# A change to a kernel

A Trainium2 kernel in raw Bass. Each change is traced through the code before it is run; then its result is given, and at the end why.

## The inputs

From the reference program:

~~~python
D_MODEL = 1024
BATCH = 1
SEQ = 512
DEPTH = 1
N_MEM = 256
XATTN_HEADS = 4
XATTN_HEAD_DIM = D_MODEL // XATTN_HEADS
D_FF = 2816
GLA_HEADS = 4
GLA_DK = 64
GLA_DV = 128
GLA_KEY_W = GLA_HEADS * GLA_DK
GLA_VAL_W = GLA_HEADS * GLA_DV
GATE_RANK = 16
GATE_TAU = 16.0
CHUNK = 64
CONV_W = 512
CONV_K = 3
D_MIX = GLA_VAL_W + CONV_W
EPS = 1e-6
IN_SPLITS = (GLA_KEY_W, GLA_KEY_W, GLA_VAL_W, GLA_VAL_W, GATE_RANK, GATE_RANK,
             CONV_W, CONV_W, CONV_W)
D_IN = sum(IN_SPLITS)
DEPTH_2 = 2
N_MIXERS = 2
N_META = 16
N_HEADS = 16
QK_NOPE_DIM = 64
QK_ROPE_DIM = 32
QK_HEAD_DIM = QK_NOPE_DIM + QK_ROPE_DIM
V_HEAD_DIM = 64
Q_LORA_RANK = 384
KV_LORA_RANK = 256
ROPE_THETA = 10000.0
Q_BLOCK = 128
POOL_WINDOWS = (2, 4, 8, 16)
N_POOL_GROUPS = len(POOL_WINDOWS)
POOL_GROUP_DIM = D_MODEL // N_POOL_GROUPS
CONV_WIDTH = 3
NORM_EPS = 1e-6
N_MLA_LAYERS = len(range(0, DEPTH_2, N_MIXERS))
N_POOL_LAYERS = DEPTH_2 - N_MLA_LAYERS
_drawn_inputs = setup_inputs
def setup_inputs(seed=0):
    out = dict(first_inputs(seed))
    for name, value in second_inputs(seed + 1).items():
        if name != "x":
            out[name + "_2"] = value
    return out
def setup_inputs(seed=0):
    import zlib
    import numpy as np
    out = dict(_drawn_inputs(seed))
    spreads = {}
    factors = {'ffn1_norm': 3.031,
     'gla_norm': 5.481,
     'conv_b': 3.444,
     'xattn_norm': 8.0,
     'mem_norm': 7.861,
     'ffn2_norm': 5.431,
     'ffn_conv_b_2': 5.291}
    for name, (base, spread) in spreads.items():
        noise = np.random.default_rng([zlib.crc32(name.encode()), seed]).standard_normal(out[name].shape)
        drawn = base * np.exp(spread * noise) if base else spread * noise
        out[name] = __import__('jax').numpy.asarray(drawn.astype(out[name].dtype))
    for name, factor in factors.items():
        out[name] = (out[name] * factor).astype(out[name].dtype)
    return out
~~~

## The kernel

This version passes the check below. Parts that the changes do not touch are left out, as marked.

~~~python
from contextlib import ExitStack
import numpy as np
import concourse.bass as bass
from concourse import mybir
F32 = mybir.dt.float32
F32R = mybir.dt.float32r
U32 = mybir.dt.uint32
ALU = mybir.AluOpType
ACT = mybir.ActivationFunctionType
AX = mybir.AxisListType
P = 128
D = 1024
# ... lines 13 to 32 left out
MH, NOPE, ROPE, VD = 16, 64, 32, 64
# ... lines 34 to 95 left out
    def wait(self, eng, key):
        eng.wait_ge(self.sem, self.order[key])
# ... lines 98 to 121 left out
def program(nc, ctx, A, out):
# ... lines 123 to 305 left out
    unit_read = sem("unit_read")
# ... lines 307 to 349 left out
    job_read = Signal(sem("job_read"))
# ... lines 351 to 432 left out
    for p in range(MH // 2):
# ... lines 434 to 463 left out
    O_OUT = PHASE["mla"] + 6 + 3 * MH // 4
# ... lines 465 to 497 left out
    def slot_free(act, n):
# ... lines 499 to 518 left out
        elif O_OUT + 5 <= n < O_OUT + KD:
            pe_m.wait(act, ("s", MH - 1, 1))
# ... lines 521 to 1634 left out
    def pe_mixer(pe):
        n = PHASE["mix"]
        H, L = (lambda k: hi(k, 1)), (lambda k: lo(k, 1))
        def unit(j, ready=None, wait=True):
            pe_unit(pe, n + j, 0, FLAT[n + j], H, L, outs_of((n + j) % 4, 1), ready, wait=wait)
        unit(0, lambda k: pe.wait_ge(x_lo, KD * D_MIX + k + 1))
# ... lines 1641 to 1646 left out
        unit(1)
        unit(2)
# ... lines 1649 to 1654 left out
        unit(3)
        unit(4)
# ... lines 1657 to 1672 left out
        for j in range(4):
            unit(9 + j, wait=False)
# ... lines 1675 to 1680 left out
        for j in range(4):
            for jj in range(2 if j < 4 else 0):
                unit(13 + 2 * j + jj)
# ... lines 1684 to 1718 left out
        def output(h, beside=None):
# ... lines 1720 to 1723 left out
            for t in range(4):
# ... lines 1725 to 1734 left out
                if t < 3 and beside:
                    tiles(beside[0], [beside[1] + t])
# ... lines 1737 to 1743 left out
        unit(21)
# ... lines 1745 to 1845 left out
    def act_mixer(act):
# ... lines 1847 to 1922 left out
        act_out_units(act, n + W_OUT, S_XAT, beside=lambda m: act_memory(act, m))
    def act_out_units(act, n, s, d=None, gain=None, beside=None):
        for m in range(KD):
# ... lines 1926 to 1930 left out
            if beside:
                beside(m)
    def dve_out_units(dve, n, s, d=None, gain=None, beside=None):
        for m in range(KD):
# ... lines 1935 to 1939 left out
            if beside:
                beside(m)
    def dve_mixer(dve, link):
# ... lines 1943 to 2104 left out
        dve_out_units(dve, n + W_OUT, S_XAT, beside=lambda m: dve_memory(dve, link, m))
# ... lines 2106 to 2123 left out
    def pe_xat(pe):
# ... lines 2125 to 2175 left out
        def beside(x):
# ... lines 2177 to 2183 left out
        def query(j):
            def ready(k):
                if j == 0:
                    pe.wait_ge(x_lo, KD * D_XAT + k + 1)
                if j >= 2 and k == KD // 2:
                    beside(2 * (j - 2))
# ... lines 2190 to 2195 left out
            if j >= 2:
                beside(2 * (j - 2) + 1)
# ... lines 2198 to 2353 left out
        turned_low(14)
        turned_low(15)
        lower(3)
        dve_out_units(dve, n + KD, S_FFN2, D_FFN2, G_FFN2)
    def fin_gain(m):
        return fin_g[:, m:m + 1] if static(m) else fin_g[:, bass.ds(m, 1)]
    def act_fin_split(act, m, j):
        if static(m) and m == 0:
            act.wait_ge(cols_ready, 4)
            nc.scalar.activation(XHI[:, :, 0:META], meta_t[:, :, :], ACT.Copy).then_inc(meta_hi, 1)
        nc.scalar.activation(XHI[:, m, META:S2], xt(m, 1), ACT.Identity, scale=fin_gain(m)).then_inc(x_hi, 1)
        act_square(act, S_FIN, m, j, xt(m, 1), S1)
    def dve_fin_split(dve, m, j):
        if static(m) and m == 0:
            dve.wait_ge(meta_hi, 1)
            nc.vector.tensor_tensor(XLO[:, :, 0:META], meta_t[:, :, :], XHI[:, :, 0:META].bitcast(F32),
                                    ALU.subtract).then_inc(meta_lo, 1)
        dve.wait_ge(x_hi, m + (KD * D_MLA + 1))
        nc.vector.scalar_tensor_tensor(XLO[:, m, META:S2], xt(m, 1), fin_gain(m), XHI[:, m, META:S2].bitcast(F32), ALU.mult,
                                       ALU.subtract).then_inc(x_lo, 1)
        dve_acc(dve, S_FIN, m, j, S1)
    def act_fin(act):
        for k in range(KD):
            if k == KD // 2:
                hi_to(act, PHASE["mla"] + 2)
            act.wait_ge(acc_done, KD * S_MLA + k - 1)
            nc.scalar.activation(sq[:, k % 2, 0:S1], xt(k, 1), ACT.Square, scale=G_FIN(k)).then_inc(sq_done, 1)
        hi_to(act, PHASE["mla"] + 3)
        act.wait_ge(norm_ms, S_MLA + 1)
        act_rsqrt(act, sd[:, 0:S2], ms[:, 0:S2]).then_inc(norm_sd, 2)
    def dve_fin(dve, link):
        dve.wait_ge(norm_sum, len([x for x in range(S_FIN + 1) if x not in PE_SUMMED]))
        fin_sum = PS[(PHASE["mla"] + 2) % 4][:, 0, :]
        nc.vector.tensor_scalar(fin_ms, fin_sum, 1.0 / D, EPS, ALU.mult, ALU.add).then_inc(norm_ms, 1)
        link(nc.vector.memset(ms[:, 0:META], EPS))
        nc.vector.tensor_copy(acc[:, 0:META], meta_sq[:, :])
        dve.wait_ge(norm_ms, S_FIN + 1)
        link(nc.vector.tensor_scalar(ms[:, META:S2], fin_ms, EPS, None, ALU.mult))
        for k in range(KD):
            dve.wait_ge(sq_done, KD * S_MLA + k + 1)
            to = acc[:, META:S2]
            if k == 0:
                nc.vector.tensor_copy(to, sq[:, 0, 0:S1]).then_inc(acc_done, 1)
            else:
                dve.wait_ge(acc_done, KD * S_MLA + k)
                nc.vector.tensor_tensor(to, to, sq[:, k % 2, 0:S1], ALU.add).then_inc(acc_done, 1)
        dve.wait_ge(norm_sum, len([x for x in range(S_MLA + 1) if x not in PE_SUMMED]))
        nc.vector.scalar_tensor_tensor(two(ms[:, 0:S2]), psv((PHASE["mla"] + 3) % 4, 2), 1.0 / D, two(ms[:, 0:S2]), ALU.mult,
                                       ALU.add).then_inc(norm_ms, 1)
        dve.wait_ge(norm_sd, S_MLA + 1)
        newton(link, rn[:, 0:S2], ms[:, 0:S2], rt[:, 0:S2], sd[:, 0:S2])
    FIN_X_AT = {14: 0, 24: 1, 34: 2, 44: 3, 54: 4, 64: 5, 70: 6, 74: 7}
    def dve_fin_x(dve, link, x):
        if x == 4:
            dve.wait_ge(fin_sd, 1)
            newton(link, fin_rn[:, :], fin_ms, rt[:, 0:S1], fin_rn[:, :])
        if x in FIN_X_AT:
            k = FIN_X_AT[x]
            link(nc.vector.scalar_tensor_tensor(xt(k, 1), xt(k, 1), G_FIN(k), fin_rn[:, :], ALU.mult, ALU.mult))
    ITEMS = (4, 2, 1, 3, 0)
    KEYS = {j: META + P * j for j in range(5)}
    QROW = {j: max(META + P * (j - 1), 0) for j in range(5)}
    OFF = {}
    for j in ITEMS:
        OFF[j] = sum((i + 1) * P for i in ITEMS[:ITEMS.index(j)])
    WIDE = PS[0][:, :, :].rearrange("p b c -> p (b c)")
    TURN = PS[2][:, :, :].rearrange("p b c -> p (b c)")
    PLACE = {4: WIDE[:, 0:528], 2: WIDE[:, 528:800], 1: WIDE[:, 800:944], 3: PS[1][:, 0, 0:400], 0: PS[1][:, 0, 400:416]}
    GROUPS = ((4, 2, 1), (3, 0))
    NI = len(ITEMS)
    PAIRS = MH // 2
    SEQ = [(2 * p + a, j) for p in range(PAIRS) for j in ITEMS for a in range(2)]
    def group_of(j):
        return 0 if j in GROUPS[0] else 1
    class Job:
        def __init__(self, unit, kind, at, last):
            self.unit, self.kind, self.at, self.last = unit, kind, at, last
    def kv_jobs(t):
        at = [("k", (a, c)) for a in range(2) for c in range(2)] + [("v", (0, 1)), ("v", (2, 3)), ("v", (4,))]
        return [Job(3 * t + 1, kind, (t,) + x if kind == "k" else (t, x), i == len(at) - 1) for i, (kind, x) in enumerate(at)]
# ... lines 2434 to 2445 stand in the diff
                JOB_AT[i - N_AHEAD].append(job)
    JOBS = FIRST_JOBS + PRE_JOBS[:N_AHEAD] + [job for x in range(len(SEQ)) for job in JOB_AT[x]]
    job_summed.declare(*[(j.kind, j.at) for j in JOBS if not j.last])
    job_read.declare(*[(j.kind, j.at) for j in JOBS if not j.last])
    JOB_BANKS = [(2, 0), (2, 1), (0, 0), (0, 1), (1, 0), (1, 1), (2, 0), (2, 1), (3, 0), (3, 1), (1, 1),
                 (3, 0), (3, 1), (1, 1), (3, 0)]
    LATE_BANK, VALUE_BANK = (1, 1), (3, 1)
    KEY_BANK = 8
    def bank_at(at):
        if at < len(JOB_BANKS):
            return JOB_BANKS[at]
        job = JOBS[at]
        return VALUE_BANK if job.kind == "k" and job.at[2] == 0 else LATE_BANK
    def job_bank(job):
        pair, c = bank_at(JOBS.index(job))
        return PS[pair][:, c, :]
    def job_ahead(job):
        at = JOBS.index(job)
        same = [i for i in range(at) if bank_at(i) == bank_at(at)]
        return JOBS[same[-1]] if same else None
    def job_wait(eng, job, n, signal, unit_signal):
        if job.last:
            eng.wait_ge(unit_signal, n + job.unit + 1)
        else:
            signal.wait(eng, (job.kind, job.at))
    SCORES_AT = {4: (2, 0), 6: (2, 1), 7: (3, 0), 9: (3, 1)}
    def scores_at(x):
        if x % (2 * NI) not in SCORES_AT:
            return None
        d, g = SCORES_AT[x % (2 * NI)]
        h = 2 * (x // (2 * NI)) + d
        return (h, g) if h < MH else None
    def pe_mla_order():
        o = [("s", h, g) for h in range(2) for g in range(2)]
        for x in range(len(SEQ)):
            o.append(("t", x))
            if scores_at(x):
                o.append(("s",) + scores_at(x))
            if x % 2 == 0 and x:
                o.append(("pv", x // 2 - 1))
        return o + [("pv", len(SEQ) // 2 - 1)]
    PROBS_AT = {0: ((1, 1),), 1: ((1, 3),), 2: ((1, 0),), 5: ((2, 4),), 6: ((2, 2), (2, 1)), 7: ((2, 3),),
                8: ((2, 0), (3, 4)), 9: ((3, 2),)}
    PROBS_FIRST = ((0, 4), (0, 2), (0, 1), (0, 3), (0, 0), (1, 4))
    def probs_at(x):
        return ([(1, 2)] if x == 0 else []) + [(2 * (x // (2 * NI)) + d, j) for d, j in PROBS_AT.get(x % (2 * NI), ()) if 2 * (x // (2 * NI)) + d < MH]
    def evac_at(x):
        p, i = x // (2 * NI), x % (2 * NI)
        if i == 5:
            return (p, 1)
        if i == 2 and p:
            return (p - 1, 0)
        return None
    def act_mla_order():
        o = [("p",) + at for at in PROBS_FIRST]
        for x in range(len(SEQ)):
            o.append(("tc", x))
            o += [("p",) + at for at in probs_at(x)]
            if evac_at(x):
                o.append(("oh",) + evac_at(x))
        return o + [("oh", PAIRS - 1, 0)]
    MAXIMA_AT = {0: (1, 1), 5: (2, 0), 7: (2, 1), 8: (3, 0)}
    def maxima_at(x):
        if x % (2 * NI) not in MAXIMA_AT:
            return None
        d, g = MAXIMA_AT[x % (2 * NI)]
        h = 2 * (x // (2 * NI)) + d
        return (h, g) if h < MH else None
    SCALED_AT = {6: ((2, 4), (2, 2)), 7: ((2, 1),), 8: ((2, 3),), 9: ((2, 0), (3, 4)), 0: ((1, 2),), 1: ((1, 1),),
                 2: ((1, 3),), 3: ((1, 0),)}
    def scaled_at(x):
        return [(2 * (x // (2 * NI)) + d, j) for d, j in SCALED_AT.get(x % (2 * NI), ()) if 2 * (x // (2 * NI)) + d < MH]
    def dve_mla_order():
        o = [("max", 0, j) for j in GROUPS[0] + GROUPS[1]] + [("pn", 0, j) for j in (4, 2, 1, 3)]
        o += [("max", 1, j) for j in GROUPS[0]] + [("pn", 0, 0), ("pn", 1, 4)]
        for x in range(len(SEQ)):
            if maxima_at(x):
                h, g = maxima_at(x)
                o += [("max", h, j) for j in GROUPS[g]]
            o += [("pn",) + at for at in scaled_at(x)]
# ... lines 2526 to 2541 left out
    def pe_mla(pe):
# ... lines 2543 to 2576 left out
        for job in FIRST_JOBS[:2]:
# ... lines 2578 to 2583 left out
        for i, job in enumerate(FIRST_JOBS[2:], 2):
# ... lines 2585 to 2589 left out
        for job in PRE_JOBS[:N_AHEAD]:
# ... lines 2591 to 2593 left out
        job_wait(pe, FIRST_JOBS[7], n, job_read, unit_read)
        for x in range(len(SEQ)):
# ... lines 2596 to 2602 left out
            if x in EARLY_OUT:
                pe_mla_out(pe, n + 3 * MH // 4, *EARLY_OUT[x])
        pe_values(pe, n, len(SEQ) // 2 - 1)
        n += 3 * MH // 4
        act_m.wait(pe, ("p", MH - 1, GROUPS[1][-1]))
# ... lines 2608 to 2619 left out
                dve_h.wait(pe, ("aa", KD - 1))
                pe_h.inc(nc.tensor.matmul(PS[SUM_PAIR][:, 0, 0:CW], ones, acc[:, 0:CW], start=True, stop=True), "sa")
        for j in range(1, KD):
            if j > 3:
                pe.wait_ge(unit_read, n + j - 2)
            pe_out_half(pe, n, j, 1, sum_a if j == 1 else None).then_inc(unit_summed, 1)
    def pe_out_half(pe, n, j, c, ready=None, ks=None):
        return pe_unit(pe, n + j, 0, FLAT[n + j], lambda k: hi(k, 2), lambda k: lo(k, 2), outs_of(out_pair(j), 2)[c:c + 1],
                       ready, signal=False, wait=False, ks=ks)
    SUM_PAIR = 2
    def pe_skewed(pe, n):
        def half(j, c, ready):
            return pe_unit(pe, n + j, 0, FLAT[n + j], lambda k: hi(k, 2), lambda k: lo(k, 2),
                           outs_of((n + j) % 4, 2)[c:c + 1], ready, signal=c == 1, wait=False)
        def sums():
            pe.wait_ge(acc_done, KD * (S_MLAP + 1))
            nc.tensor.matmul(PS[SUM_PAIR][:, 1, 0:CW], ones, acc[:, CW:S2], start=True, stop=True).then_inc(norm_sum, 1)
            dve_h.wait(pe, ("ah", KD - 1))
            pe_h.inc(nc.tensor.matmul(PS[SUM_PAIR][:, 0, 0:CW], ones, acc[:, 0:CW], start=True, stop=True), "sha")
        def first_a(k):
            if k == 3:
                sums()
            dve_h.wait(pe, ("la", k))
        act_h.wait(pe, ("ma", KD - 1))
        half(0, 0, first_a)
        half(1, 0, None)
        half(2, 0, None)
        dve_h.wait(pe, "msha")
        half(3, 0, None)
        pe.wait_ge(unit_read, n)
        half(0, 1, lambda k: pe.wait_ge(x_lo, KD * D_CF0 + k + 1))
        half(1, 1, None)
        def sum_b(k):
            if k == 4:
                pe.wait_ge(acc_done, KD * (S_CF0 + 1))
                nc.tensor.matmul(PS[SUM_PAIR][:, 1, 0:CW], ones, acc[:, CW:S2], start=True, stop=True).then_inc(norm_sum, 1)
        half(2, 1, sum_b)
        pe.wait_ge(norm_ms, S_CF0 + 1)
        half(3, 1, None)
    EARLY_OUT = {x: (j, ks) for x, j, ks in (
        (len(SEQ) - 9, 0, range(0, 1)), (len(SEQ) - 8, 0, range(1, 2)), (len(SEQ) - 7, 0, range(2, 3)),
        (len(SEQ) - 6, 0, range(3, 4)), (len(SEQ) - 5, 0, range(4, 5)), (len(SEQ) - 4, 0, range(5, 6)),
        (len(SEQ) - 3, 0, range(6, 7)))}
    def out_pair(j):
        return (0, 1, 3)[j % 3]
    def pe_mla_out(pe, n, j, ks):
        if ks[0] == 0 and j == 0:
            act_m.wait(pe, ("p", MH - 1, GROUPS[0][-1]))
            dve_m.wait(pe, ("ol", PAIRS - 3, 0))
        if j == 0 and ks[0] == KD - 2:
            dve_m.wait(pe, ("ol", PAIRS - 2, 0))
        pe_unit(pe, n + j, 0, FLAT[n + j], lambda k: hi(k, 2), lambda k: lo(k, 2), outs_of(out_pair(j), 2),
                signal=ks[-1] == KD - 1, wait=ks[0] == 0, ks=ks)
    def pe_job(pe, n, job):
        ahead = job_ahead(job)
        if ahead:
            job_wait(pe, ahead, n, job_read, unit_read)
        if job.kind == "k" and job.at[0] and job.at[2] == 0:
            dve_m.wait(pe, ("ol", 2 * job.at[0] - 2, 1))
        m = n + job.unit
        pe.wait_ge(lo_done, 2 * (m + 1))
        s, bank = m % SPLIT, job_bank(job)
        if job.kind == "v":
            for i, j in enumerate(job.at[1]):
                for k in range(2):
                    c0 = (2 + k) * 2 * P
                    wh, wl = w_hi[:, s, c0:c0 + 2 * P], w_lo[:, s, c0:c0 + 2 * P]
                    for w, x, st, sp_ in ((wh, ckv_hi, k == 0, False), (wl, ckv_hi, False, False), (wh, ckv_lo, False, k == 1)):
                        ins = nc.tensor.matmul(bank[:, i * 256:(i + 1) * 256], x[:, k, j * P:(j + 1) * P], w, start=st, stop=sp_)
        else:
            _, a, c = job.at
            x_hi_, x_lo_, kt = (cq_hi, cq_lo, 3) if job.kind == "q" else (ckv_hi, ckv_lo, 2)
            for k in range(kt):
                c0 = (2 * k + a) * P
                wh, wl = w_hi[:, s, c0:c0 + P], w_lo[:, s, c0:c0 + P]
                for w, x, st, sp_ in ((wh, x_hi_, k == 0, False), (wh, x_lo_, False, False), (wl, x_hi_, False, k == kt - 1)):
                    ins = nc.tensor.matmul(bank[:, 0:CW], w, x[:, k, c * CW:(c + 1) * CW], start=st, stop=sp_)
        if job.last:
            ins.then_inc(unit_summed, 1)
        else:
            job_summed.inc(ins, (job.kind, job.at))
    def pe_scores(pe, n, h, g):
        if g == 0:
            pe.wait_ge(unit_read, n + q_jobs(h // 2)[0].unit + 1)
            job_read.wait(pe, ("k", (h // 4, 1, 1)))
        if h:
            for j in GROUPS[g]:
                act_m.wait(pe, ("p", h - 1, j))
        def product(j, c0, c1, start, stop):
            q, k = q4[:, h % 4, QROW[j]:QROW[j] + P], k8[:, h % 8, c0:c1]
            return nc.tensor.matmul(PLACE[j][:, c0:c1], q, k, start=start, stop=stop)
        if g == 0:
            product(4, 0, 512, True, True)
            product(4, 512, 528, True, False)
            product(2, 0, KEYS[2], False, False)
            ins = product(1, 0, KEYS[1], False, True)
        else:
            product(3, 0, KEYS[3], True, False)
            ins = product(0, 0, KEYS[0], False, True)
        pe_m.inc(ins, ("s", h, g))
    def turn_at(x):
        h, j = SEQ[x]
        at = 512 * (h % 2) if j < 4 else 0
        return TURN[:, at:at + (j + 1) * P]
    def pe_turn(pe, x):
        h, j = SEQ[x]
        dve_m.wait(pe, ("pn", h, j))
        if x and (j == 4 or (j == 2 and h % 2 == 0)):
            act_m.wait(pe, ("tc", x - 1))
        elif x >= 2:
            act_m.wait(pe, ("tc", x - 2))
        for i in range(j + 1):
            k0 = OFF[j] + i * P
            ins = nc.tensor.transpose(turn_at(x)[:, i * P:(i + 1) * P], pr[:, h % 2, k0:k0 + P], ident)
        pe_m.inc(ins, ("t", x))
    def pe_values(pe, n, y):
        p, j = y // NI, ITEMS[y % NI]
        if p == 0 and j == 4:
            job_wait(pe, PRE_JOBS[1], n, job_read, unit_read)
        if p == 0 and j == 2:
            job_wait(pe, PRE_JOBS[3], n, job_read, unit_read)
        if p and j == 4:
            dve_m.wait(pe, ("ol", p - 1, 1))
            if p % 2 and p // 2 + 1 < MH // 4:
                job_read.wait(pe, ("k", (p // 2 + 1, 1, 0)))
        if p and j == 2:
            dve_m.wait(pe, ("ol", p - 1, 0))
        if j == 4 and p % 2 == 0:
            pe.wait_ge(unit_read, n + kv_jobs(p // 2)[0].unit + 1)
        act_m.wait(pe, ("tc", 2 * y + 1))
        nq = META if j == 0 else P
        for i in range(j + 1):
            for a in range(2):
                h, p0 = 2 * p + a, VD * a
                dst = PS[3][p0:p0 + VD, 1, 0:P] if j == 4 else PS[3][p0:p0 + VD, 0, QROW[j]:QROW[j] + nq]
                ins = nc.tensor.matmul(dst, v4[:, h // 4 % 2, i, h % 4 * VD:(h % 4 + 1) * VD], pt[:, (2 * y + a) % 4, i, 0:nq],
                                       start=(i == 0), stop=(i == j))
        pe_m.inc(ins, ("pv", y))
    def prob(h, j):
        return pr[:, h % 2, OFF[j]:OFF[j] + KEYS[j]]
    def evacuated(part):
        return (slice(0, 400), PS[3][:, 0, 0:400]) if part == 0 else (slice(400, S2), PS[3][:, 1, 0:P])
    HI_AT = {5: 4, 9: 5}
    HELD_AT = {73: 2, 74: 3, 76: 4, 77: 5, 79: 6}
    A_HALF, B_HALF = slice(0, CW), slice(CW, S2)
    SQ_B = [sq[:, 0, A_HALF], sq[:, 1, A_HALF], sq[:, 0, B_HALF], sq[:, 1, B_HALF], g_act[:, A_HALF], g_act[:, B_HALF],
            hid[:, A_HALF], hid[:, B_HALF]]
    pe_h.declare(*[("oa", j) for j in range(1, KD)], "sa", "sha")
    act_h.declare(("qa", 0), *[(a, j) for j in range(1, KD) for a in ("qa", "ma")], "sda",
                  *[(a, k) for k in range(KD) for a in ("ha", "qh")], "sdha")
    dve_h.declare(*[("aa", j) for j in range(KD)], "msa",
                  *[(a, k - d) for k in range(KD + 2) for a, d in (("ps", 0), ("la", 1), ("pa", 0), ("ah", 2)) if 0 <= k - d < KD],
                  "msha")
    def act_mla(act):
        n = PHASE["mla"]
        hi_to(act, n + 4)
        for t in range(5):
            if t in (1, 3):
                hi_to(act, n + 5 + t // 2)
            act.wait_ge(unit_read, n + t + 1)
            h, _, g, _, _ = latent(t)
            act_m.inc(nc.scalar.activation(h, cq[:, t % 3, :], ACT.Identity, scale=g), ("chi", t))
            if t >= 2:
                dve_m.wait(act, ("cacc", t - 2))
            act_m.inc(nc.scalar.activation(sq[:, t % 2, 0:S2], cq[:, t % 3, :], ACT.Square), ("csq", t))
        dve_m.wait(act, "qms")
        act_m.inc(act_rsqrt(act, sd[:, 0:S2], ms[:, 0:S2]), "qsd")
# ... lines 2787 to 2817 left out
        for x in range(len(SEQ)):
            t, i = x // (4 * NI), x % (4 * NI)
            if i in HI_AT:
                hi_to(act, n + min(3 * t + HI_AT[i], 3 * MH // 4 + 1))
# ... lines 2822 to 2824 left out
            for b, at in enumerate(probs_at(x)):
                if b == 1 and i == 18:
                    hi_to(act, n + min(3 * t + 6, 3 * MH // 4 + 1))
                probs(*at)
            if i == 19:
                hi_to(act, n + min(3 * t + 6, 3 * MH // 4 + 1))
# ... lines 2831 to 2888 left out
    def dve_mla(dve, link):
# ... lines 2890 to 2924 left out
        for job in FIRST_JOBS:
# ... lines 2926 to 2954 left out
        for x in range(len(SEQ)):
            beside = JOB_AT[x - 1] if x else ()
            jobs_first = x % (2 * NI) == 0
            if jobs_first:
                for job in beside:
# ... lines 2960 to 2962 left out
            if not jobs_first:
                for job in beside:
# ... lines 2965 to 3045 left out
    def dve_job(dve, n, job):
# ... lines 3047 to 3066 left out
        else:
            job_read.inc(r[-1], (job.kind, job.at))
# ... lines 3069 to 3715 left out
~~~

## The check

Each version is built for the chip and then run in the instruction-level simulator with its race detector on. The run must end, and the outputs must be finite and agree with the reference within bounds. A version can fail by a data race, a semaphore race, a deadlock, NaN or inf, wrong values, a read of memory that it has not written, or a refusal by the build. The simulator fills memory that was never written with NaN and refuses most reads of bytes that still belong to an earlier tile. The race detector takes semaphore waits and drains, with what follows from them, as order. Queue order serves between TensorE's matmuls and transposes, except in the row-tile case below; on another engine it does not order a compute instruction's write after an earlier compute instruction's read, whatever the distance. It also counts as data races, when nothing orders them, two engines on one PSUM bank and 32-partition quadrant, reads included; two matmuls from different row tiles of one tiling mode into one bank and quadrant; and two Pool instructions in which different Q7 cores both read or both write the same 16 partitions, the cores being counted from each operand's start partition. A wait on an engine's compute instruction covers its earlier compute instructions. Most reads of SBUF or PSUM bytes last written under another tensor's name are refused, padding included.

## Change 1, to the kernel above

~~~diff
--- before.py
+++ after.py
@@ -2434,12 +2434,13 @@
     def q_jobs(p):
         return [Job(3 * (p // 2) + 2 * (p % 2), "q", (p, a, c), a == 1 and c == 1) for a in range(2) for c in range(2)]
     FIRST_JOBS = q_jobs(0) + kv_jobs(0)
+    LAST_SLOTS = (0, 1, 4, 5)
     JOB_SLOTS = (0, 1, 2, 3, 4, 5, 6, 7, 8, 9, 10, 11, 14, 16, 18)
     PRE_JOBS, N_AHEAD = q_jobs(1), 2
     JOB_AT = {x: [] for x in range(len(SEQ))}
     for t in range(MH // 4):
         beside = q_jobs(2 * t + 1) + (q_jobs(2 * t + 2) + kv_jobs(t + 1) if t + 1 < MH // 4 else [])
-        for i, job in zip(JOB_SLOTS, beside):
+        for i, job in zip(JOB_SLOTS if t + 1 < MH // 4 else LAST_SLOTS, beside):
             if t or i >= len(PRE_JOBS):
                 JOB_AT[4 * NI * t + i].append(job)
             elif i >= N_AHEAD:
~~~

### Trace

1. The diff has one hunk. It adds `LAST_SLOTS = (0, 1, 4, 5)` and zips `beside` with it when `t + 1 < MH // 4` is false. The edit moves entries of `JOB_AT`, hence where jobs are issued on PE and read on DVE. No tile, shape or signal name is new. The signals concerned are `unit_summed`, `unit_read`, `job_summed`, `job_read`, and the `("s", h, g)` increments in `pe_m`.

2. Sizes. MH = 16, so MH // 4 = 4 and t runs 0..3. NI = 5, PAIRS = 8 and `len(SEQ)` = 80. For t = 0..2 the list `beside` has 4 + 4 + 7 = 15 jobs against the 15 entries of `JOB_SLOTS`, so nothing changes there. For t = 3 it is `q_jobs(7)`, four jobs, against four slots, so none is dropped.

3. Places for t = 3, with base 4*NI*3 = 60. Before: x = 60, 61, 62, 63. After: (7,0,0) at 60, (7,0,1) at 61, (7,1,0) at 64, (7,1,1) at 65. The unit is 3*(7//2) + 2*(7%2) = 9 + 2 = 11, and `last` is true only for a = 1, c = 1, the job now at 65.

4. Does the bank assignment move? `JOBS` is built by walking x upward, and the four jobs keep their order, so every index and `bank_at` result is unchanged. They lie beyond the 15 entries of `JOB_BANKS` and are of kind "q", so each takes `LATE_BANK` (1, 1). `job_ahead` names the same predecessors, and `if ahead: job_wait(pe, ahead, ...)` still guards each rewrite. The `declare` lists are also unchanged. This closes.

5. Who needs the result of unit 11? `SCORES_AT` has 4: (2, 0). At x = 64, x % 10 = 4 and h = 2*6 + 2 = 14, so PE's order has `("s", 14, 0)` at x = 64. `pe_scores` with g == 0 begins with `pe.wait_ge(unit_read, n + q_jobs(h // 2)[0].unit + 1)`, that is n + 12. That value belongs to unit 11's last job: `job_wait` shows that a last job's read is signalled through `unit_read` at n + unit + 1. `dve_job`'s printed else branch gives `job_read` to the others.

6. A middle trip for comparison, t = 1: `q_jobs(3)` sits at x = 20..23 and scores (6, 0) at x = 24. `q_jobs(4)` sits at 24..27 and scores (8, 0) at 34. In each case the last job precedes the scores. For t = 0 the first pair's jobs come from `PRE_JOBS`, at or before x = 1, before scores (2, 0) at x = 4. Only t = 3 now has the last job, at 65, after its consumer at 64.

7. Can PE issue job 65 earlier than slot 65? The lines of PE's loop body, 2596 to 2602, are left out. If it takes `JOB_AT[x]` at x, PE stands in `pe_scores` at x = 64 waiting for a read of a bank whose matmul is later in its own queue. The question is whether any other placement on PE could escape, so DVE is traced separately.

8. DVE's printed loop has `beside = JOB_AT[x - 1] if x else ()`, so it reads the job of slot 65 at x = 66. `MAXIMA_AT` has 5: (2, 0), so at x = 65 h = 14 and the order holds `("max", 14, j)` for j in (4, 2, 1). These maxima read the scores that PE writes under `("s", 14, 0)`. The emission in left-out lines follows `dve_mla_order`, which puts them at x = 65, ahead of x = 66. Before the change the last read was at DVE x = 64, before those maxima.

9. The cycle: DVE's maximum of head 14 at x = 65 needs the scores; the scores need `unit_read` >= n + 12; that increment comes from DVE's read at x = 66, behind the maximum in DVE's strict FIFO queue. This holds wherever PE places the job. With PE at `JOB_AT[x]` there is also the cycle of step 7.

10. Could another unit raise `unit_read` to n + 12? The mixer has 3*MH // 4 = 12 units, 0 to 11, so unit 11 is the twelfth. The first out unit begins with `EARLY_OUT` at x = 71 and completes later still. No later unit can stand in.

11. Weighing: banks, order and declarations hold; all four jobs are still emitted. The stop at x = 64 for head 14 is met on every schedule, before any output of this layer is written, and no wrong read precedes it. The forecast is a deadlock.

Verdict before the run: it deadlocks (chance of passing: 2 in 100).

### Result

The version deadlocked.

~~~text
DeadlockException: Deadlock detected!
simulate(): machine quiescent with 31 timeline(s) still parked — deadlock:
  core 0 I-15815: parked on SemWait { wait: SyncWait { sync_type: semaphore, id: 107, ant_name: Some("unit_read"), wait_mode: sem_ge_imm, wait_value: Some(219), wait_reg: None }, receive_overhead_ns: 12 }
  core 0 I-2065: parked on SemWait { wait: SyncWait { sync_type: semaphore, id: 104, ant_name: Some("hi_done"), wait_mode: sem_ge_imm, wait_value: Some(441), wait_reg: None }, receive_overhead_ns: 35 }
  core 0 I-24122: parked on SemWait { wait: SyncWait { sync_type: semaphore, id: 152, ant_name: Some("pe_m"), wait_mode: sem_ge_imm, wait_value: Some(128), wait_reg: None }, receive_overhead_ns: 7 }
[cut]
~~~

## Why change 1 failed

Another version passed the same check. Against the failing version:

~~~diff
--- before.py
+++ after.py
@@ -2701,7 +2701,10 @@
             job_summed.inc(ins, (job.kind, job.at))
     def pe_scores(pe, n, h, g):
         if g == 0:
-            pe.wait_ge(unit_read, n + q_jobs(h // 2)[0].unit + 1)
+            if h % 2:
+                pe.wait_ge(unit_read, n + q_jobs(h // 2)[0].unit + 1)
+            else:
+                job_read.wait(pe, ("q", (h // 2, 0, 1)))
             job_read.wait(pe, ("k", (h // 4, 1, 1)))
         if h:
             for j in GROUPS[g]:
~~~

The deadlock is a wait on a pair's last query job for a head that precedes it. `LAST_SLOTS` puts the jobs of `q_jobs(7)` at x = 60, 61, 64 and 65, so unit 11's last job, (7, 1, 1), is at 65. `SCORES_AT` puts `("s", 14, 0)` at x = 64, where `pe_scores` waits for `unit_read` >= n + 12. The parked value 219 fits n = 207. DVE reads job 65 only at x = 66, by `JOB_AT[x - 1]`, after the maxima of head 14 at x = 65, which need those scores. If PE takes `JOB_AT[x]` at x (its lines are left out), the job's matmul also stands behind the wait. The `pe_m` >= 128 wait is likely a consumer of those scores; the message names no pair.

The repair cures this. Even heads wait for `("q", (h // 2, 0, 1))`, for head 14 the job at 61, read by DVE at x = 62. Odd heads keep the `unit_read` wait: head 15's scores are at x = 67, after the read at 66. In the original kernel the last job sat at 63 and was read at 64, so the stricter wait was harmless.

The rule comes from the code: an increment that follows its waiter in a cycle of in-order queues never arrives. A chip would hang too, since the Trainium skill's PSUM page calls the VectorE queue strict FIFO and its hang guide lists unsatisfiable semaphore waits as a cause.

The trace in hindsight. The forecast was right. Steps 5, 8 and 9 decided it: the wait for n + 12 at x = 64 against the DVE read at x = 66, behind the maxima at x = 65. Step 7 rested on the left-out PE loop, and step 8 on left-out DVE lines for the place of the maxima; the parked `unit_read` wait at 219 supports the cycle but does not print those lines. The repair passing with `LAST_SLOTS` kept settles that the slot placement itself is workable, and that the too-strong wait for even heads was the fault. No second fault was named.

To carry over. When jobs are moved to later slots, compare the slot of each group's last job, and the slot where its reader runs, with the first consumer that waits on the whole group's count, and check whether that consumer needs only an earlier job.
